# Two transformer layers: latent and sparse attention, then routed experts

A Trainium2 kernel in Tile, and a series of changes to it. Each change is traced through the code, then its result is given.

Each of the two layers projects 512 tokens, runs eight latent-attention heads and eight index-selected heads, normalises, routes every token to two of 16 experts, and combines the results. Matrix products run mostly as high and low float32r parts on the tensor engine into PSUM tags `mm`, `tr` and `pv`; scalar, vector and gpsimd split, mask, normalise and reduce. Most weights stream through six `big` slots and are split into four `hl` slots, while the working tiles share the tags `u4` and `u5`. For each expert a bounds-checked gather fills `xg`, and a scatter writes `ydr`; a conditional block in `overflow` serves tokens beyond 128 per expert. Tile derives every semaphore from the tile accesses and gives each tile its slot at its first write.

## The inputs

The reference program's inputs, by name, type and shape:

~~~text
x: float32 [1, 512, 1024]
w_in: float32 [2, 1024, 1608]
q_norm_g: float32 [2, 384]
w_q_up: float32 [2, 384, 768]
kv_norm_g: float32 [2, 256]
w_uk: float32 [2, 256, 512]
w_uv: float32 [2, 256, 512]
w_o: float32 [2, 1024, 1024]
ln1_g: float32 [2, 1024]
ln1_b: float32 [2, 1024]
router_w: float32 [1024, 16]
router_bias: float32 [16]
w_gate: float32 [2, 16, 1024, 512]
w_up: float32 [2, 16, 1024, 512]
w_down: float32 [2, 16, 512, 1024]
ln2_g: float32 [2, 1024]
ln2_b: float32 [2, 1024]
~~~

## The kernel

This version passes the check below.

~~~python
import numpy as np
from contextlib import ExitStack
import concourse.bass as bass
import concourse.tile as tile
from concourse import mybir
from concourse._compat import with_exitstack
F32 = mybir.dt.float32
BF = mybir.dt.bfloat16
F16 = mybir.dt.float16
F32R = mybir.dt.float32r
I32 = mybir.dt.int32
AF = mybir.ActivationFunctionType
OP = mybir.AluOpType
AX = mybir.AxisListType
L, T, D = 2, 512, 1024
NT = T // 128
NE, FF = 16, 512
ALPHA = (2.0 * L) ** 0.25
CAP = 128
BIG = 1e30
NU4, NU5, NXG, NBIG, NHL = 10, 2, 2, 6, 4
POOL_EVERY = 4
LOWER = 1500
SC_MLA = 96.0 ** -0.5
SC_IDX = 32.0 ** -0.5
SC_IW = 8.0 ** -0.5
T_S, T_IQ, T_DKV, T_KVA, T_QA, T_DQ = 0, 1, 3, 4, 6, 9
N_COLT = 13
_C = {}
_off = 0
for _n, _w in (("id", 128), ("cte", 512), ("cto", 512), ("cm", 512), ("dist", 512),
               ("d0", 128), ("rik", 128), ("rkr", 128), ("rdk", 128), ("ones", 128),
               ("lt", 16), ("gw", 16), ("slot", 128), ("tok2", 4), ("slope", 8)):
    _C[_n] = (_off, _w)
    _off += _w
NCONST = _off
def make_rows():
    t = np.arange(128)[:, None] + 128 * np.arange(NT)[None, :] - 512
    return np.stack([t, 2 * t], axis=1)[..., None].repeat(NE, -1).reshape(128, 2 * NT * NE)
def make_consts():
    c = np.zeros((128, NCONST), np.float32)
    def put(name, a):
        o, w = _C[name]
        c[:, o:o + w] = a
    p = np.arange(128)[:, None]
    j = np.arange(128)[None, :]
    half = 16
    inv = (np.float32(10000.0) ** (-np.arange(half, dtype=np.float32) / np.float32(half))).astype(np.float32)
    ang = (np.arange(T, dtype=np.float32)[None, :] * inv[:, None]).astype(np.float32)
    cos = np.cos(ang).astype(np.float32)
    sin = np.sin(ang).astype(np.float32)
    cos2 = np.concatenate([cos, cos])
    sin2 = np.concatenate([-sin, sin])
    one = np.ones((64, T), np.float32)
    put("id", np.eye(128))
    put("cte", np.concatenate([one, cos2, sin2]))
    put("cto", np.concatenate([cos2, sin2, one]))
    base = p - (np.arange(512)[None, :] - 384)
    put("cm", np.where(base >= 0, 0.0, BIG))
    put("dist", base)
    put("d0", np.where(p >= j, p - j, 1e33))
    put("rik", p == (j % 32))
    put("rkr", (p == 64 + j % 32) | (p == 96 + j % 32))
    put("rdk", p == (j % 64))
    put("ones", 1.0)
    lt = (np.arange(4)[None, :] < np.arange(4)[:, None]).astype(np.float32)
    put("lt", np.broadcast_to(lt.reshape(1, 16), (128, 16)))
    put("gw", np.broadcast_to(np.tile(4.0 - np.arange(4), 4)[None], (128, 16)))
    put("slot", np.broadcast_to(np.arange(128)[None, :] + 1.0, (128, 128)))
    put("tok2", 2 * (p + 128 * np.arange(4)[None, :]))
    put("slope", np.broadcast_to(2.0 ** -(np.arange(8) + 1.0), (128, 8)))
    return c
@with_exitstack
def block_kernel(ctx, tc, xT0, x0, win, wqk, wuv, wo, gvec, lnp, rw, rb, wgu, wdn, consts, stripd, rowsd, out):
    nc = tc.nc
    PS = bass.MemoryType.PSUM
    cst = ctx.enter_context(tc.tile_pool(name="cst", bufs=1))
    big = ctx.enter_context(tc.tile_pool(name="big", bufs=NBIG))
    hlp = ctx.enter_context(tc.tile_pool(name="hlp", bufs=NHL))
    sl = ctx.enter_context(tc.tile_pool(name="sl", bufs=1))
    sm = ctx.enter_context(tc.tile_pool(name="sm", bufs=2))
    psp = ctx.enter_context(tc.tile_pool(name="psp", bufs=1, space=PS))
    drm = ctx.enter_context(tc.tile_pool(name="drm", bufs=1, space=bass.MemoryType.DRAM))
    cn = cst.tile([128, NCONST], F32, name="cn")
    strip = cst.tile([128, 512], BF, name="strip")
    gv = cst.tile([128, L, 21], F32, name="gv")
    rwt = cst.tile([128, 8, NE], F32, name="rwt")
    rbt = cst.tile([128, NE], F32, name="rbt")
    rv = cst.tile([128, 2, NT * NE], F16, name="rv")
    def C(name, a=0, b=None):
        o, w = _C[name]
        return cn[:, o + a:o + (w if b is None else b)]
    ident = C("id")
    def load_consts():
        nc.sync.dma_start(gv, gvec)
        nc.sync.dma_start(cn, consts)
        nc.sync.dma_start(strip, stripd)
        nc.sync.dma_start(rwt, rw)
        nc.sync.dma_start(rv.rearrange("p c m -> p (c m)"), rowsd)
        nc.sync.dma_start(rbt, bass.AP(tensor=rb.tensor, offset=rb.offset, ap=[[0, 128], [1, NE]]))
    XG = [cst.tile([128, D], F32, name=f"xg{i}") for i in range(NXG)]
    for t in XG:
        nc.gpsimd.memset(t, 0.0)
    def u4(name, dt=F32):
        return sl.tile([128, 1024], dt, name=name, tag="u4", bufs=NU4)
    def u4p(name, dt=F32):
        t = u4(name, dt)
        return t[:, :512], t[:, 512:]
    def u5(name):
        return sl.tile([128, 1280], F32, name=name, tag="u5", bufs=NU5)
    def ps(tag):
        return psp.tile([128, 512], F32, name=tag, bufs={"mm": 4, "tr": 2, "pv": 2}[tag])
    def bigt(dt=F32):
        return big.tile([128, 4096], dt, name="big")
    nlo = [0]
    def lo_part(lo, src, hi, sbuf):
        nlo[0] += 1
        e = nc.gpsimd if sbuf and nlo[0] % POOL_EVERY == 0 else nc.vector
        e.tensor_sub(lo, src, hi.bitcast(F32))
    def split(hi, lo, src, sbuf=False):
        nc.scalar.copy(hi, src)
        lo_part(lo, src, hi, sbuf)
    def granule(raw, g):
        t = hlp.tile([128, 2, 1024], F32R, name="hl")
        split(t[:, 0], t[:, 1], raw[:, g * 1024:(g + 1) * 1024], True)
        return t[:, 0], t[:, 1]
    def rsqrt(v, n, tag):
        h = sm.tile([128, n], I32, name=tag + "h")
        nc.vector.tensor_scalar(h, v.bitcast(I32), 1, None, op0=OP.logical_shift_right)
        z = sm.tile([128, n], F32, name=tag + "y")
        nc.vector.tensor_scalar(z.bitcast(I32), h, -1.0, float(0x5f3759df), op0=OP.mult, op1=OP.add)
        for it in range(3):
            a = sm.tile([128, n], F32, name=tag + "a")
            if n == 1:
                nc.vector.scalar_tensor_tensor(a, z, v, z, op0=OP.mult, op1=OP.mult)
            else:
                nc.vector.tensor_mul(a, z, z)
                nc.vector.tensor_mul(a, a, v)
            z2 = sm.tile([128, n], F32, name=tag + "y")
            if it < 2:
                nc.vector.scalar_tensor_tensor(z2, a, (3.0, 12.0)[it], z, op0=OP.subtract, op1=OP.mult)
            else:
                nc.vector.tensor_scalar(a, a, -1.0 / 8192, 3.0 / 32, op0=OP.mult, op1=OP.add)
                nc.vector.tensor_mul(z2, z, a)
            z = z2
        return z
    def layer_norm(z, s0, s1, g, b, out):
        nm = sm.tile([128, 1], F32, name="lnm")
        nc.vector.tensor_scalar(nm, s0, s1, -1.0 / D, op0=OP.add, op1=OP.mult)
        q = sm.tile([128, 1], F32, name="lnq")
        jk = u4("jk")
        nc.scalar.activation(jk, z, AF.Square, bias=nm, accum_out=q)
        nc.vector.scalar_tensor_tensor(out, z, nm, g, op0=OP.add, op1=OP.mult)
        v = sm.tile([128, 1], F32, name="lnv")
        nc.vector.tensor_scalar(v, q, 1.0 / D, 1e-5, op0=OP.mult, op1=OP.add)
        r = rsqrt(v, 1, "ln")
        nc.vector.scalar_tensor_tensor(out, out, r, b, op0=OP.mult, op1=OP.add)
        return nm, r
    def transpose4(src, c0):
        p = ps("tr")
        for k in range(4):
            nc.tensor.transpose(p[:, k * 128:(k + 1) * 128], src[:, c0 + k * 128:c0 + (k + 1) * 128], ident)
        return p
    def ln_params(l, i):
        r = []
        for k in (2 * i, 2 * i + 1):
            t = u4("lnp")
            a = lnp[l, k]
            nc.sync.dma_start(t, bass.AP(tensor=a.tensor, offset=a.offset, ap=[[0, 128], [1, D]]))
            r.append(t)
        return r
    xdr = [drm.tile([T, D], F32, name=f"xdr{l}") for l in range(L)]
    ydr = [drm.tile([2 * T, D], F32, name=f"ydr{l}") for l in range(L)]
    x1d = drm.tile([T, D], F32, name="x1d")
    def mm3(p, wh, wl, xh, xl, first, last):
        n = len(wh)
        for k in range(n):
            nc.tensor.matmul(p, wh[k], xh[k], start=(first and k == 0), stop=False)
            nc.tensor.matmul(p, wh[k], xl[k], start=False, stop=False)
        for k in range(n):
            nc.tensor.matmul(p, wl[k], xh[k], start=False, stop=(last and k == n - 1))
    def load_win(l, s, wraw):
        w = bigt()
        n = min(4, N_COLT - 4 * s) * 1024
        nc.sync.dma_start(w[:, :n], win[l, :, 4 * s * 1024:4 * s * 1024 + n])
        wraw[s] = w
    def attention(l, xh, xl, wraw, x_dram):
        xh = xh.rearrange("p (k t) -> p k t", k=8)
        xl = xl.rearrange("p (k t) -> p k t", k=8)
        def raw(s):
            if s not in wraw:
                load_win(l, s, wraw)
            return wraw[s]
        def proj(ct):
            th, tl = granule(raw(ct // 4), ct % 4)
            if ct + 2 < N_COLT:
                raw((ct + 2) // 4)
            wh = [th[:, k * 128:(k + 1) * 128] for k in range(8)]
            wl = [tl[:, k * 128:(k + 1) * 128] for k in range(8)]
            p = ps("mm")
            mm3(p, wh, wl, [xh[:, k, :] for k in range(8)], [xl[:, k, :] for k in range(8)], True, True)
            return p
        ke, ko = u4p("ke")
        p = proj(T_S)
        S, SR = u4p("S")
        nc.scalar.copy(S, p)
        nc.vector.tensor_mul(SR[64:128], p[64:128], C("cte")[64:128])
        iq = u4p("iq")
        for i in range(2):
            p = proj(T_IQ + i)
            nc.scalar.copy(iq[i], p)
        p = proj(T_DKV)
        dkv, sq2 = u4p("dkv")
        nc.scalar.copy(dkv, p)
        ik4, dk2 = u4p("kk")
        p = ps("mm")
        nc.tensor.matmul(p, C("rik"), S, start=True, stop=True)
        nc.scalar.copy(ik4, p)
        p = ps("mm")
        nc.tensor.matmul(p, C("rkr")[64:128], SR[64:128], start=True, stop=True)
        nc.scalar.copy(ke[64:128], p[64:128])
        nc.scalar.copy(ko[0:64], p[0:64])
        p = ps("mm")
        nc.tensor.matmul(p, C("rdk"), dkv, start=True, stop=True)
        nc.scalar.copy(dk2, p)
        dvt = sm.tile([128, NT, 64], F32, name="dvt", bufs=1)
        iwt = sm.tile([128, NT, 8], F32, name="iwt", bufs=1)
        p = transpose4(dkv, 0)
        nc.scalar.copy(dvt, p.rearrange("p (a b) -> p a b", a=NT)[:, :, 64:128])
        p = transpose4(S, 0)
        nc.scalar.activation(iwt, p.rearrange("p (a b) -> p a b", a=NT)[:, :, 32:40], AF.Copy, scale=SC_IW)
        DDt = u4("dd")
        DD3 = sm.tile([128, 128], F32, name="dd3", bufs=1)
        DD = [[C("d0")], [DDt[:, 0:256]], [DDt[:, 256:640]], [DDt[:, 640:1024], DD3]]
        for i in range(1, NT):
            n = 128 * (i + 1)
            acc, work = u4p("aw")
            rel = None
            for h in range(8):
                p = ps("mm")
                b = 32 * (h % 4)
                nc.tensor.matmul(p[:, :n], iq[h // 4][b:b + 32, i * 128:(i + 1) * 128], ik4[b:b + 32, :n],
                                 start=True, stop=True)
                if h % 2 == 0:
                    rel = u4p("rel")
                r = rel[h % 2]
                nc.scalar.activation(r[:, :n], p[:, :n], AF.Relu, scale=SC_IDX)
                w = iwt[:, i, h:h + 1]
                if h == 0:
                    nc.vector.scalar_tensor_tensor(acc[:, :n], r[:, :n], w, C("cm", 384 - 128 * i),
                                                   op0=OP.mult, op1=OP.subtract)
                else:
                    nc.vector.scalar_tensor_tensor(acc[:, :n], r[:, :n], w, acc[:, :n],
                                                   op0=OP.mult, op1=OP.add)
            keep = tc.cur_priority
            tc.cur_priority = keep + LOWER
            src = acc
            for _ in range(16):
                m8 = sm.tile([128, 8], F32, name="m8")
                nc.vector.max(m8, src[:, :n])
                nc.vector.match_replace(work[:, :n], m8, src[:, :n], -3e38)
                src = work
            nc.vector.tensor_tensor(work[:, :n], work[:, :n], acc[:, :n], op=OP.is_equal)
            o = 0
            for dd in DD[i]:
                w = dd.shape[1]
                nc.vector.scalar_tensor_tensor(dd, work[:, o:o + w], 1e33,
                                               C("dist", 384 - 128 * i + o, 384 - 128 * i + o + w),
                                               op0=OP.mult, op1=OP.add)
                o += w
            tc.cur_priority = keep
        kvg = u4p("kvg")
        sqk = u4p("sqk")
        for i in range(2):
            p = proj(T_KVA + i)
            nc.scalar.activation(kvg[i], p, AF.Copy, scale=gv[:, l, 3 + i:4 + i])
            nc.scalar.activation(sqk[i], p, AF.Square)
        nc.gpsimd.tensor_add(sqk[0], sqk[0], sqk[1])
        qg01 = u4p("qg01")
        qg2, dgt = u4p("qg2")
        qg = [qg01[0], qg01[1], qg2]
        sqq = list(u4p("sqq")) + [sq2]
        for i in range(3):
            p = proj(T_QA + i)
            nc.scalar.activation(qg[i], p, AF.Copy, scale=gv[:, l, i:i + 1])
            nc.scalar.activation(sqq[i], p, AF.Square)
            if i:
                nc.gpsimd.tensor_add(sqq[0], sqq[0], sqq[i])
        p = ps("pv")
        for j, q in enumerate((sqk[0], sqq[0])):
            for t in range(NT):
                nc.tensor.matmul(p[:, j * 4 + t:j * 4 + t + 1], q[:, t * 128:(t + 1) * 128], C("ones", 0, 1),
                                 start=True, stop=True)
        ms = sm.tile([128, 8], F32, name="ms")
        nc.vector.tensor_scalar(ms[:, 0:4], p[:, 0:4], 1.0 / 256, 1e-6, op0=OP.mult, op1=OP.add)
        nc.vector.tensor_scalar(ms[:, 4:8], p[:, 4:8], 1.0 / 384, 1e-6, op0=OP.mult, op1=OP.add)
        rs = rsqrt(ms, 8, "rms")
        bc = []
        for j, f in ((0, 1.0), (1, -SC_MLA)):
            p = ps("pv")
            for t in range(NT):
                dg = dgt[:, t * 128:(t + 1) * 128]
                nc.vector.tensor_scalar(dg, ident, rs[:, j * 4 + t:j * 4 + t + 1], f, op0=OP.mult, op1=OP.mult)
                nc.tensor.matmul(p[:, t * 128:(t + 1) * 128], C("ones"), dg, start=True, stop=True)
            bc.append(p)
        ckv = kvg
        for i in range(2):
            nc.vector.tensor_mul(ckv[i], kvg[i], bc[0])
        cte, cto = u4p("ct")
        nc.vector.tensor_mul(cte, C("cte"), bc[1])
        nc.vector.tensor_mul(cto, C("cto"), bc[1])
        wq = bigt()
        nc.sync.dma_start(wq, wqk[l])
        wqu = wq[:, :3072].rearrange("p (h k m) -> p h k m", h=8, k=3)
        wuk = wq[:, 3072:].rearrange("p (k m) -> p k m", k=2)
        wv = u4("wv").rearrange("p (k m) -> p k m", k=2)
        nc.sync.dma_start(wv, wuv[l])
        dqV = bigt().rearrange("p (a b) -> p a b", a=8)
        for i in range(4):
            p = proj(T_DQ + i)
            nc.scalar.activation(dqV[:, i, :], p, AF.Copy, scale=-0.125)
        for t in range(NT):
            p = ps("mm")
            for k in range(2):
                nc.tensor.matmul(p, ckv[k][:, t * 128:(t + 1) * 128], wv[:, k, :], start=(k == 0), stop=(k == 1))
            nc.scalar.copy(dqV[:, 4 + t, :], p)
        ch, cl = bigt(F32R), bigt(F32R)
        ptb = bigt()
        npt = [0]
        PTO = [0, 512, 896, 1152]
        PO = [0, 128, 384, 768]
        def softmax_T(score, mask):
            o = (npt[0] % 3) * 1280
            npt[0] += 1
            pt = ptb[:, o:o + 1280]
            mn = sm.tile([128, NT], F32, name="mn")
            su = sm.tile([128, NT], F32, name="su")
            P = u5("P")
            for i in range(NT):
                n = 128 * (i + 1)
                p = ps("mm")
                score(p[:, :n], i, n)
                e = P[:, PO[i]:PO[i] + n]
                nc.vector.tensor_tensor_reduce(out=e, in0=p[:, :n], in1=mask(i, n), scale=1.0, scalar=3e38,
                                               op0=OP.add, op1=OP.min, accum_out=mn[:, i:i + 1])
                nc.scalar.activation(e, e, AF.Exp, bias=mn[:, i:i + 1], scale=-1.0, accum_out=su[:, i:i + 1])
            rc = sm.tile([128, NT], F32, name="rc")
            nc.vector.reciprocal(rc, su)
            for i in range(NT):
                n = 128 * (i + 1)
                e = P[:, PO[i]:PO[i] + n]
                nc.vector.tensor_scalar(e, e, rc[:, i:i + 1], None, op0=OP.mult)
            for kb in range(NT):
                p = ps("tr")
                for i in range(kb, NT):
                    nc.tensor.transpose(p[:, (i - kb) * 128:(i - kb + 1) * 128],
                                        P[:, PO[i] + kb * 128:PO[i] + (kb + 1) * 128], ident)
                w = 512 - 128 * kb
                nc.scalar.copy(pt[:, PTO[kb]:PTO[kb] + w], p[:, :w])
            return pt
        def pv(pts, val, j):
            p = ps("pv")
            for kb in range(NT):
                for s in range(2):
                    nc.tensor.matmul(p[s * 64:(s + 1) * 64, kb * 128:], val(s, kb),
                                     pts[s][:, PTO[kb]:PTO[kb] + 512 - 128 * kb],
                                     start=(kb == 0), stop=(kb == NT - 1), skip_group_check=True)
            split(ch[:, j * 512:(j + 1) * 512], cl[:, j * 512:(j + 1) * 512], p)
        for hp in range(4):
            p = ps("mm")
            for k in range(2):
                nc.tensor.matmul(p, wuk[:, k, hp * 128:(hp + 1) * 128], ckv[k], start=(k == 0), stop=(k == 1))
            nc.scalar.copy(ke[0:64], p[0:64])
            nc.scalar.copy(ko[64:128], p[64:128])
            pts = []
            q2 = u4p("q")
            for s in range(2):
                h = 2 * hp + s
                p = ps("mm")
                for k in range(3):
                    nc.tensor.matmul(p, wqu[:, h, k, :], qg[k], start=(k == 0), stop=(k == 2))
                q = q2[s]
                nc.vector.tensor_mul(q, p, cto if s else cte)
                kk = ko if s else ke
                def score(o, i, n):
                    nc.tensor.matmul(o, q[:, i * 128:(i + 1) * 128], kk[:, :n], start=True, stop=True)
                pts.append(softmax_T(score, lambda i, n: C("cm", 384 - 128 * i)))
            pv(pts, lambda s, kb: dqV[:, 4 + kb, (2 * hp + s) * 64:(2 * hp + s + 1) * 64], hp)
        for hp in range(4):
            pts = []
            for s in range(2):
                h = 2 * hp + s
                b = 64 * s
                def score(o, i, n):
                    nc.tensor.matmul(o, dqV[b:b + 64, hp, i * 128:(i + 1) * 128], dk2[b:b + 64, :n],
                                     start=True, stop=True)
                mt = {}
                def mask(i, n):
                    if i % 2 == 0:
                        mt[0] = u4("mh")
                    o = 0 if i % 2 == 0 else 128 * i
                    m = mt[0][:, o:o + n]
                    c = 0
                    for dd in DD[i]:
                        w = dd.shape[1]
                        nc.gpsimd.tensor_tensor(m[:, c:c + w], dd, C("slope", h, h + 1).to_broadcast([128, w]),
                                                op=OP.mult)
                        c += w
                    return m
                pts.append(softmax_T(score, mask))
            pv(pts, lambda s, kb: dvt[:, kb, :], 4 + hp)
        ch = ch.rearrange("p (k t) -> p k t", k=8)
        cl = cl.rearrange("p (k t) -> p k t", k=8)
        wos = []
        for i in range(2):
            w = bigt()
            nc.sync.dma_start(w, wo[l, i])
            if i == 0:
                wos += [granule(w, j) for j in range(4)]
            else:
                for a in range(2):
                    t = bigt(F32R)
                    for b in range(2):
                        th, tl = (t[:, (2 * b + c) * 1024:(2 * b + c + 1) * 1024] for c in range(2))
                        split(th, tl, w[:, (2 * a + b) * 1024:(2 * a + b + 1) * 1024], True)
                        wos.append((th, tl))
        g, b = ln_params(l, 0)
        wgb = sm.tile([128, 8, 2, NE], F32, name="wgb", bufs=1)
        for j in range(2):
            nc.gpsimd.tensor_tensor(wgb[:, :, j, :], rwt,
                                    gv[:, l, 5 + 8 * j:13 + 8 * j][:, :, None].to_broadcast([128, 8, NE]), op=OP.mult)
        p = ps("pv")
        for k in range(8):
            nc.tensor.matmul(p[:, :2 * NE], C("ones"), wgb[:, k], start=(k == 0), stop=(k == 7))
        c01 = sm.tile([128, 2 * NE], F32, name="c01", bufs=1)
        nc.scalar.copy(c01, p[:, :2 * NE])
        pre = {("gu", 0): load_gu(l, 0)}
        R = route_tiles()
        lg = sm.tile([128, NT * NE], F32, name="lg", bufs=1)
        for t in range(NT):
            lastt = t == NT - 1
            z = u4("z")
            nc.sync.dma_start(z, x_dram[t * 128:(t + 1) * 128, :])
            ss = sm.tile([128, 2], F32, name="lns")
            pp = [ps("mm"), ps("mm")]
            for ii in ((0,), (1,)) if lastt else ((0, 1),):
                for k in range(8):
                    wh, wl = wos[k]
                    xa, xb = (x[:, k, t * 128:(t + 1) * 128] for x in (ch, cl))
                    for x, w, first, last in ((xa, wh, k == 0, False), (xa, wl, False, False), (xb, wh, False, k == 7)):
                        for i in ii:
                            nc.tensor.matmul(pp[i], x, w[:, i * 512:(i + 1) * 512], start=first, stop=last)
            if lastt:
                pre["gu", 1] = load_gu(l, 1)
            xt = u4p("xt")
            pl = ps("pv")
            for i in range(2):
                zi = z[:, i * 512:(i + 1) * 512]
                nc.vector.scalar_tensor_tensor(zi, zi, ALPHA, pp[i], op0=OP.mult, op1=OP.add,
                                               accum_out=ss[:, i:i + 1])
            x1 = u4("x1")
            nm, rs = layer_norm(z, ss[:, 0:1], ss[:, 1:2], g, b, x1)
            st = (nc.sync if t >= 2 else nc.scalar).dma_start(xdr[l][t * 128:(t + 1) * 128, :], x1)
            for i in range(2):
                nc.scalar.copy(xt[i], transpose4(z, 512 * i))
                for k in range(4 * i, 4 * i + 4):
                    nc.tensor.matmul(pl[:, :NE], xt[i][:, (k % 4) * 128:(k % 4 + 1) * 128], wgb[:, k, 0, :],
                                     start=(k == 0), stop=(k == 7))
            lt = lg[:, t * NE:(t + 1) * NE]
            nc.vector.scalar_tensor_tensor(lt, c01[:, :NE], nm, pl[:, :NE], op0=OP.mult, op1=OP.add)
            nc.vector.scalar_tensor_tensor(lt, lt, rs, c01[:, NE:], op0=OP.mult, op1=OP.add)
            if t == NT - 2:
                route(R, lg, 0, NT - 1)
        with tc.issue_after(st.ins):
            pre["wd", 0] = load_wd(l, 0)
            pre["gu", 2] = load_gu(l, 2)
        route(R, lg, NT - 1, NT)
        return R, pre
    def load_gu(l, e):
        ws = []
        for k in range(2):
            w = bigt()
            nc.sync.dma_start(w, wgu[l, e, :, 4096 * k:4096 * (k + 1)])
            ws.append(w)
        return ws
    def load_wd(l, e):
        w = bigt()
        nc.sync.dma_start(w, wdn[l, e])
        return w
    def route_tiles():
        W = NT * NE
        R = {n: sm.tile([128, W], F32, name="r_" + n, bufs=1) for n in ("pos", "a2", "gm")}
        R["sel"] = sm.tile([128, W], BF, name="r_sel", bufs=1)
        R["gates"] = sm.tile([128, 2 * NT], F32, name="r_gates", bufs=1)
        R["cmi"] = sm.tile([128, 1], I32, name="r_cmi", bufs=1)
        R["rv"] = sm.tile([128, NT * NE], F16, name="r_rv", bufs=1)
        R["scr"] = u4("route")
        R["o"] = 0
        return R
    def route(R, lg, ta, tb):
        n = tb - ta
        W = n * NE
        cs = slice(ta * NE, tb * NE)
        def st(m=W):
            t = R["scr"][:, R["o"]:R["o"] + m]
            R["o"] += m
            return t
        def tok(t):
            return t.rearrange("p (t e) -> p t e", t=n)
        def v4(t):
            return t.rearrange("p (g a b) -> p g a b", a=4, b=4)
        def v16(t):
            return t.rearrange("p (g a) -> p g a", a=16)
        G = 4 * n
        gm = R["gm"][:, cs]
        sel = R["sel"][:, cs]
        bia = st()
        nc.scalar.activation(gm, lg[:, cs], AF.Tanh, scale=0.5)
        nc.vector.tensor_scalar(gm, gm, 0.5, 0.5, op0=OP.mult, op1=OP.add)
        nc.vector.tensor_add(tok(bia), tok(gm), rbt[:, None, :].to_broadcast([128, n, NE]))
        b4 = bia.rearrange("p (g j) -> p g j", j=4)
        pr = st(G * 6).rearrange("p (g j) -> p g j", j=6)
        nc.vector.tensor_add(pr[:, :, 0:3], b4[:, :, 0:3], b4[:, :, 1:4])
        nc.vector.tensor_add(pr[:, :, 3:5], b4[:, :, 0:2], b4[:, :, 2:4])
        nc.vector.tensor_add(pr[:, :, 5:6], b4[:, :, 0:1], b4[:, :, 3:4])
        gs = st(G)
        nc.vector.reduce_max(gs, pr, axis=AX.X)
        gs4 = gs.rearrange("p (t g) -> p t g", t=n)
        mx = st(n)
        nc.vector.reduce_max(mx, gs4, axis=AX.X)
        ge = st(G)
        ge4 = ge.rearrange("p (t g) -> p t g", t=n)
        nc.vector.tensor_tensor(ge4, gs4, mx[:, :, None].to_broadcast([128, n, 4]), op=OP.is_equal)
        nc.vector.tensor_mul(ge, ge, C("gw", 0, G))
        nc.vector.reduce_max(mx, ge4, axis=AX.X)
        nc.vector.tensor_tensor(ge4, ge4, mx[:, :, None].to_broadcast([128, n, 4]), op=OP.is_equal)
        t1, t2 = st(4 * W), st(4 * W)
        lt = C("lt")[:, None, :].to_broadcast([128, G, 16])
        bj = b4[:, :, :, None].to_broadcast([128, G, 4, 4])
        bi = b4[:, :, None, :].to_broadcast([128, G, 4, 4])
        nc.vector.tensor_tensor(v4(t1), bi, bj, op=OP.is_ge)
        nc.vector.tensor_tensor(v4(t2), bi, bj, op=OP.is_gt)
        nc.vector.tensor_mul(v16(t1), v16(t1), lt)
        nc.vector.tensor_max(t1, t1, t2)
        rk = st()
        nc.vector.reduce_sum(rk, t1.rearrange("p (a b) -> p a b", b=4), axis=AX.X)
        nc.vector.scalar_tensor_tensor(sel.rearrange("p (g j) -> p g j", j=4), rk.rearrange("p (g j) -> p g j", j=4),
                                       1.5, ge[:, :, None].to_broadcast([128, G, 4]), op0=OP.is_lt, op1=OP.mult)
        pc = ps("pv")
        for t in range(ta, tb):
            o = (t - ta) * NE
            for u in range(t + 1):
                nc.tensor.matmul(pc[:, o:o + NE], strip[:, 128:256] if u < t else strip[:, 0:128],
                                 R["sel"][:, u * NE:(u + 1) * NE], start=(u == 0), stop=(u == t))
        nc.vector.tensor_mul(R["pos"][:, cs], pc[:, :W], sel)
        R["t1"] = t1
    def route_rest(R):
        W = NT * NE
        sel, gm, a2 = R["sel"], R["gm"], R["a2"]
        scr = u4("route2")
        t1, ws = scr[:, :4 * W], scr[:, 4 * W:4 * W + NT]
        def tok(t):
            return t.rearrange("p (t e) -> p t e", t=NT)
        lt = C("lt")[:, None, :].to_broadcast([128, 16, 16])
        s4 = sel.rearrange("p (g j) -> p g j", j=4)
        nc.vector.tensor_tensor(t1.rearrange("p (g a b) -> p g a b", a=4, b=4),
                                s4[:, :, None, :].to_broadcast([128, 16, 4, 4]),
                                s4[:, :, :, None].to_broadcast([128, 16, 4, 4]), op=OP.mult)
        t16 = t1.rearrange("p (g a) -> p g a", a=16)
        nc.vector.tensor_mul(t16, t16, lt)
        nc.vector.reduce_sum(a2, t1.rearrange("p (a b) -> p a b", b=4), axis=AX.X)
        nc.vector.tensor_add(R["rv"], rv[:, 1], a2)
        cmx = scr[:, 4 * W + NT:4 * W + NT + 1]
        nc.vector.reduce_max(cmx, R["pos"], axis=AX.X)
        pm = ps("tr")
        nc.tensor.transpose(pm[0:1, 0:128], cmx, ident)
        cm1 = scr[:, 4 * W + NT + 1:4 * W + NT + 2]
        nc.vector.reduce_max(cm1[0:1], pm[0:1, 0:128], axis=AX.X)
        nc.vector.tensor_copy(R["cmi"][0:1], cm1[0:1])
        nc.vector.tensor_mul(gm, gm, sel)
        nc.vector.reduce_sum(ws, tok(gm), axis=AX.X)
        nc.vector.reciprocal(ws, ws)
        nc.vector.scalar_tensor_tensor(tok(gm), tok(gm), 0.5, ws[:, :, None].to_broadcast([128, NT, NE]),
                                       op0=OP.mult, op1=OP.mult)
        t2 = scr[:, 5 * W:6 * W]
        nc.vector.tensor_mul(t1[:, :W], gm, a2)
        nc.vector.reduce_sum(R["gates"][:, NT:], tok(t1[:, :W]), axis=AX.X)
        nc.vector.tensor_sub(t2, gm, t1[:, :W])
        nc.vector.reduce_sum(R["gates"][:, :NT], tok(t2), axis=AX.X)
    def silu_mul(h, pg, pu):
        nc.scalar.activation(h, pg, AF.Tanh, scale=0.5)
        nc.vector.scalar_tensor_tensor(h, h, 1.0, pg, op0=OP.add, op1=OP.mult)
        nc.vector.tensor_mul(h, h, pu)
    def ffn_plain(l, e, xg):
        def piece(w, k):
            t = u4("wp")
            nc.sync.dma_start(t, w[l, bass.ds(e, 1), :, k * 1024:(k + 1) * 1024].rearrange("o p m -> p (o m)"))
            return t
        xt = u4p("xt")
        for i in range(2):
            nc.scalar.copy(xt[i], transpose4(xg, 512 * i))
        pg, pu = ps("mm"), ps("mm")
        for k in range(8):
            lhs = xt[k // 4][:, (k % 4) * 128:(k % 4 + 1) * 128]
            w = piece(wgu, k)
            nc.tensor.matmul(pg, lhs, w[:, :FF], start=(k == 0), stop=(k == 7))
            nc.tensor.matmul(pu, lhs, w[:, FF:], start=(k == 0), stop=(k == 7))
        h, hT = u4p("h")
        silu_mul(h, pg, pu)
        nc.scalar.copy(hT, transpose4(h, 0))
        py = [ps("pv"), ps("pv")]
        for k in range(4):
            w = piece(wdn, k)
            for i in range(2):
                nc.tensor.matmul(py[i], hT[:, k * 128:(k + 1) * 128], w[:, i * 512:(i + 1) * 512],
                                 start=(k == 0), stop=(k == 3))
        for i in range(2):
            nc.scalar.copy(xg[:, i * 512:(i + 1) * 512], py[i])
    def experts(l, r, pre):
        scat = []
        st = {}
        def fetch(e):
            oh = sm.tile([128, NT, 128], F16, name="oh")
            pos = r["pos"].rearrange("p (t e) -> p t e", t=NT)[:, :, e:e + 1]
            nc.vector.tensor_tensor(oh, C("slot")[:, None, :].to_broadcast([128, NT, 128]),
                                    pos.to_broadcast([128, NT, 128]), op=OP.is_equal)
            ii = sm.tile([128, 2], I32, name="ii", bufs=4)
            xg = XG[e % NXG]
            st[e] = dict(xg=xg, ii=ii, oh=oh)
            index(e, 0)
            nc.gpsimd.indirect_dma_start(out=xg, out_offset=None, in_=xdr[l],
                                         in_offset=bass.IndirectOffsetOnAxis(ap=ii[:, 0:1], axis=0),
                                         bounds_check=T - 1, oob_is_err=False)
        def index(e, j):
            p = ps("pv")
            for t in range(NT):
                m = (r["rv"] if j else rv[:, 0])[:, t * NE + e:t * NE + e + 1]
                nc.tensor.matmul(p[:, 0:1], st[e]["oh"][:, t, :], m, start=(t == 0), stop=(t == NT - 1))
            nc.vector.tensor_scalar(st[e]["ii"][:, j:j + 1], p[:, 0:1], (512.0, 1024.0)[j], None, op0=OP.add)
        def rows_T(e, i):
            if i == 0:
                st[e]["x"] = u4("xh", F32R), u4("xl", F32R)
            xh, xl = st[e]["x"]
            p = transpose4(st[e]["xg"], 512 * i)
            split(xh[:, i * 512:(i + 1) * 512], xl[:, i * 512:(i + 1) * 512], p)
        def gate_up(e, between):
            xh, xl = st[e]["x"]
            pg, pu = ps("mm"), ps("mm")
            for k in range(8):
                if k in between:
                    between[k]()
                wh, wl = granule(pre["gu", e][k // 4], k % 4)
                a, b = xh[:, k * 128:(k + 1) * 128], xl[:, k * 128:(k + 1) * 128]
                for x, w, last in ((a, wh, False), (b, wh, False), (a, wl, k == 7)):
                    nc.tensor.matmul(pg, x, w[:, :512], start=(k == 0 and x is a and w is wh), stop=last)
                    nc.tensor.matmul(pu, x, w[:, 512:], start=(k == 0 and x is a and w is wh), stop=last)
            h = u4("h")[:, :512]
            silu_mul(h, pg, pu)
            st[e]["h"] = h
        def h_T(e):
            p = transpose4(st[e]["h"], 0)
            hh, hl = u4p("hT", F32R)
            split(hh, hl, p)
            st[e]["hT"] = (hh, hl)
        def down(e):
            hh, hl = st[e]["hT"]
            py = [ps("pv"), ps("pv")]
            for k in range(4):
                wh, wl = granule(pre["wd", e], k)
                a, b = hh[:, k * 128:(k + 1) * 128], hl[:, k * 128:(k + 1) * 128]
                for x, w, last in ((a, wh, False), (b, wh, False), (a, wl, k == 3)):
                    for i in range(2):
                        nc.tensor.matmul(py[i], x, w[:, i * 512:(i + 1) * 512],
                                         start=(k == 0 and x is a and w is wh), stop=last)
            y = u4("y")
            for i in range(2):
                nc.scalar.copy(y[:, i * 512:(i + 1) * 512], py[i])
            s = nc.gpsimd.indirect_dma_start(out=ydr[l], in_=y, in_offset=None,
                                             out_offset=bass.IndirectOffsetOnAxis(ap=st[e]["ii"][:, 1:2], axis=0),
                                             bounds_check=2 * T - 1, oob_is_err=False)
            for o in scat:
                tc.declare_no_dep(s.ins, o.ins, reason="rows of other tokens")
            scat.append(s)
        fetch(0)
        fetch(1)
        route_rest(r)
        index(0, 1)
        index(1, 1)
        overflow(l, r)
        rows_T(0, 0)
        rows_T(0, 1)
        for e in range(NE):
            between = {}
            if e:
                between[2] = lambda: h_T(e - 1)
            if e + 1 < NE:
                between[5] = lambda: rows_T(e + 1, 0)
                between[6] = lambda: rows_T(e + 1, 1)
            if e + 2 < NE:
                between[7] = lambda: (fetch(e + 2), index(e + 2, 1))
            gate_up(e, between)
            if e:
                down(e - 1)
            if e + 1 < NE and ("wd", e + 1) not in pre:
                pre["wd", e + 1] = load_wd(l, e + 1)
            if e + 3 < NE:
                pre["gu", e + 3] = load_gu(l, e + 3)
        gb = ln_params(l, 1)
        wraw = {}
        if l + 1 < L:
            for i in range(2):
                load_win(l + 1, i, wraw)
        h_T(NE - 1)
        down(NE - 1)
        return gb, wraw
    def overflow(l, r):
        cnt = nc.values_load(r["cmi"][0:1, 0:1], min_val=0, max_val=T,
                             skip_runtime_bounds_check_because="a count of at most T tokens")
        od = drm.tile([NE, 128, NT], F32, name=f"od{l}")
        with tc.If(cnt > CAP):
            W = NT * NE
            scr = u4("oscr")
            ov, de = scr[:, :W], scr[:, W:2 * W]
            om = scr[:, 2 * W:3 * W].rearrange("p (e m) -> p e m", e=NE)
            nc.vector.tensor_scalar(ov, r["pos"], float(CAP) + 0.5, None, op0=OP.is_gt)
            d3 = de.rearrange("p (t e) -> p t e", t=NT)
            nc.vector.tensor_add(d3, r["a2"].rearrange("p (t e) -> p t e", t=NT),
                                 C("tok2")[:, :, None].to_broadcast([128, NT, NE]))
            nc.vector.tensor_scalar(de, de, -4096.0, None, op0=OP.add)
            nc.vector.tensor_mul(de, de, ov)
            nc.vector.tensor_scalar(de, de, 4096.0, None, op0=OP.add)
            nc.vector.tensor_copy(om, de.rearrange("p (t e) -> p e t", t=NT))
            nc.sync.dma_start(od.rearrange("e p m -> p e m"), om)
            with tc.For_i(0, NE, 1) as e:
                oe = sm.tile([128, NT], F32, name="o_oe", bufs=1)
                nc.sync.dma_start(oe, od[bass.ds(e, 1)].rearrange("o p m -> p (o m)"))
                oi = sm.tile([128, NT], I32, name="o_oi", bufs=1)
                nc.vector.tensor_copy(oi, oe)
                for t in range(NT):
                    xr = u4("xr")
                    nc.sync.dma_start(xr, xdr[l][t * 128:(t + 1) * 128, :])
                    ffn_plain(l, e, xr)
                    nc.gpsimd.indirect_dma_start(out=ydr[l],
                                                 out_offset=bass.IndirectOffsetOnAxis(ap=oi[:, t:t + 1], axis=0),
                                                 in_=xr, in_offset=None, bounds_check=2 * T - 1, oob_is_err=False)
    def combine(l, r, g, b):
        last = l == L - 1
        xh, xl = (None, None) if last else (bigt(F32R), bigt(F32R))
        ga = r["gates"]
        ys, xs = [], []
        for t in range(NT):
            xr = u4("xr")
            nc.sync.dma_start(xr, xdr[l][t * 128:(t + 1) * 128, :])
            xs.append(xr)
        for t in range(NT):
            if t % 2 == 0:
                yt = bigt()
            y = yt[:, (t % 2) * 2048:(t % 2 + 1) * 2048]
            nc.sync.dma_start(y, ydr[l][2 * t * 128:2 * (t + 1) * 128, :].rearrange("(p a) d -> p (a d)", a=2))
            ys.append(y)
        for t in range(NT):
            z, y0, y1 = xs[t], ys[t][:, :D], ys[t][:, D:]
            g0, g1 = ga[:, t:t + 1], ga[:, NT + t:NT + t + 1]
            nc.scalar.mul(z, z, ALPHA)
            if t == 0:
                nc.vector.scalar_tensor_tensor(z, y0, g0, z, op0=OP.mult, op1=OP.add)
            else:
                nc.scalar.activation(y0, y0, AF.Copy, scale=g0)
                nc.gpsimd.tensor_add(z, z, y0)
            ss = sm.tile([128, 1], F32, name="cs")
            nc.vector.scalar_tensor_tensor(z, y1, g1, z, op0=OP.mult, op1=OP.add, accum_out=ss)
            layer_norm(z, ss, 0.0, g, b, z)
            if last:
                nc.scalar.dma_start(out[t * 128:(t + 1) * 128, :], z)
            else:
                nc.scalar.dma_start(x1d[t * 128:(t + 1) * 128, :], z)
                for i in range(2):
                    p = transpose4(z, 512 * i).rearrange("p (a b) -> p a b", a=4)
                    c = (slice(None), slice(4 * i, 4 * i + 4), slice(t * 128, (t + 1) * 128))
                    split(xh.rearrange("p (k t) -> p k t", k=8)[c], xl.rearrange("p (k t) -> p k t", k=8)[c], p)
        return xh, xl
    xf, xh, xl = bigt(), bigt(F32R), bigt(F32R)
    w0 = bigt()
    for i in range(4):
        c = slice(i * 1024, (i + 1) * 1024)
        nc.sync.dma_start(xf[:, c], xT0[:, c])
        nc.sync.dma_start(w0[:, c], win[0, :, c])
        split(xh[:, c], xl[:, c], xf[:, c], True)
    load_consts()
    src = x0
    wraw = {0: w0}
    for l in range(L):
        r, pre = attention(l, xh, xl, wraw, src)
        (g, b), wraw = experts(l, r, pre)
        xh, xl = combine(l, r, g, b)
        src = x1d
def layouts(a):
    c = np.ascontiguousarray
    x = a["x"].reshape(T, D)
    w = a["w_in"]
    qa, kva, kr, dq, dk, dv, iq, ik, iw = np.split(w, np.cumsum([384, 256, 32, 512, 64, 64, 256, 32]), axis=2)
    sw = np.concatenate([kr[:, :, 16:], kr[:, :, :16]], axis=2)
    pad = np.zeros((L, D, 24), w.dtype)
    cols = np.concatenate([ik, iw, pad, kr, sw, iq, dk, dv, kva, qa, dq], axis=2)
    win = c(cols.reshape(L, 8, 128, N_COLT, 128).transpose(0, 2, 3, 1, 4)).reshape(L, 128, N_COLT * 1024)
    q = a["w_q_up"].reshape(L, 384, 8, 96)
    heads = []
    for h in range(8):
        nope, rope = q[:, :, h, :64], q[:, :, h, 64:]
        swap = np.concatenate([rope[..., 16:], rope[..., :16]], axis=2)
        heads.append(np.concatenate([rope, swap, nope] if h % 2 else [nope, rope, swap], axis=2))
    wqu = np.stack(heads, axis=2).reshape(L, 3, 128, 8, 128).transpose(0, 2, 3, 1, 4).reshape(L, 128, 3072)
    wuk = a["w_uk"].reshape(L, 2, 128, 512).transpose(0, 2, 1, 3).reshape(L, 128, 1024)
    gv = np.concatenate([a["q_norm_g"].reshape(L, 3, 128), a["kv_norm_g"].reshape(L, 2, 128),
                         a["ln1_g"].reshape(L, 8, 128), a["ln1_b"].reshape(L, 8, 128)], axis=1)
    lnp = np.stack([a["ln1_g"], a["ln1_b"], a["ln2_g"], a["ln2_b"]], axis=1)
    gu = np.concatenate([a["w_gate"].reshape(L, NE, 8, 128, FF), a["w_up"].reshape(L, NE, 8, 128, FF)], axis=4)
    return {
        "xT0": c(x.T.reshape(8, 128, T).transpose(1, 0, 2)).reshape(128, 8 * T),
        "x0": c(x),
        "win": win,
        "wqk": c(np.concatenate([wqu, wuk], axis=2)),
        "wuv": c(a["w_uv"].reshape(L, 2, 128, 512).transpose(0, 2, 1, 3)),
        "wo": c(a["w_o"].reshape(L, 2, 4, 128, D).transpose(0, 1, 3, 2, 4)).reshape(L, 2, 128, 4096),
        "gvec": c(gv.transpose(2, 0, 1)),
        "lnp": c(lnp),
        "rw": c(a["router_w"].reshape(8, 128, NE).transpose(1, 0, 2)),
        "rb": c(a["router_bias"].reshape(1, NE)),
        "wgu": c(gu.transpose(0, 1, 3, 2, 4)).reshape(L, NE, 128, 8 * 1024),
        "wdn": c(a["w_down"].reshape(L, NE, 4, 128, D).transpose(0, 1, 3, 2, 4)).reshape(L, NE, 128, 4096),
        "consts": make_consts(),
        "stripd": (np.arange(512)[None, :] >= np.arange(128)[:, None]).astype(mybir.dt.np(BF)),
        "rowsd": make_rows().astype(mybir.dt.np(F16)),
    }
def kernel(**inputs):
    import concourse.bacc as bacc
    from concourse.bass_utils import run_bass_kernel_spmd
    nc = bacc.Bacc("TRN2", target_bir_lowering=False, num_devices=1)
    arrays = layouts({k: np.asarray(v) for k, v in inputs.items()})
    args = [nc.dram_tensor(n, v.shape, mybir.dt.from_np(v.dtype), kind="ExternalInput").ap()
            for n, v in arrays.items()]
    args.append(nc.dram_tensor("out_0_dram", (1, T, D), F32, kind="ExternalOutput").ap()
                .rearrange("b t d -> (b t) d"))
    with tile.TileContext(nc) as tc:
        block_kernel(tc, *args)
    r = run_bass_kernel_spmd(nc, [arrays], core_ids=[0])
    return r.results[0]["out_0_dram"]
~~~

## The check

Each version is built for the chip and then run in the instruction-level simulator with its race detector on. The run must end, and the outputs must be finite and agree with the reference within bounds. A version can fail by a data race (a PSUM bank conflict among them), a semaphore race, a deadlock, NaN or inf, wrong values, a read of memory that it has not written, or a refusal by the build. The simulator fills memory that was never written with NaN and refuses most reads of bytes that still belong to an earlier tile. Tile gives a tile its slot at its first write; tiles of one tag take their slots in the order in which the code first writes them, while other ready work may be reordered; a deadlock over slots is found when the kernel is built.

## Change 1, to the kernel above

~~~diff
--- before.py
+++ after.py
@@ -18,7 +18,7 @@
 ALPHA = (2.0 * L) ** 0.25
 CAP = 128
 BIG = 1e30
-NU4, NU5, NXG, NBIG, NHL = 10, 2, 2, 6, 4
+NU4, NU5, NBIG, NHL = 12, 2, 6, 4
 POOL_EVERY = 4
 LOWER = 1500
 SC_MLA = 96.0 ** -0.5
@@ -98,9 +98,6 @@
         nc.sync.dma_start(rwt, rw)
         nc.sync.dma_start(rv.rearrange("p c m -> p (c m)"), rowsd)
         nc.sync.dma_start(rbt, bass.AP(tensor=rb.tensor, offset=rb.offset, ap=[[0, 128], [1, NE]]))
-    XG = [cst.tile([128, D], F32, name=f"xg{i}") for i in range(NXG)]
-    for t in XG:
-        nc.gpsimd.memset(t, 0.0)
     def u4(name, dt=F32):
         return sl.tile([128, 1024], dt, name=name, tag="u4", bufs=NU4)
     def u4p(name, dt=F32):
@@ -161,13 +158,15 @@
         for k in range(4):
             nc.tensor.transpose(p[:, k * 128:(k + 1) * 128], src[:, c0 + k * 128:c0 + (k + 1) * 128], ident)
         return p
+    last_load, last_mask = [None], [None]
     def ln_params(l, i):
         r = []
-        for k in (2 * i, 2 * i + 1):
-            t = u4("lnp")
-            a = lnp[l, k]
-            nc.sync.dma_start(t, bass.AP(tensor=a.tensor, offset=a.offset, ap=[[0, 128], [1, D]]))
-            r.append(t)
+        with tc.issue_after(last_load[0]):
+            for k in (2 * i, 2 * i + 1):
+                t = u4("lnp")
+                a = lnp[l, k]
+                nc.sync.dma_start(t, bass.AP(tensor=a.tensor, offset=a.offset, ap=[[0, 128], [1, D]]))
+                r.append(t)
         return r
     xdr = [drm.tile([T, D], F32, name=f"xdr{l}") for l in range(L)]
     ydr = [drm.tile([2 * T, D], F32, name=f"ydr{l}") for l in range(L)]
@@ -182,7 +181,7 @@
     def load_win(l, s, wraw):
         w = bigt()
         n = min(4, N_COLT - 4 * s) * 1024
-        nc.sync.dma_start(w[:, :n], win[l, :, 4 * s * 1024:4 * s * 1024 + n])
+        last_load[0] = nc.sync.dma_start(w[:, :n], win[l, :, 4 * s * 1024:4 * s * 1024 + n]).ins
         wraw[s] = w
     def attention(l, xh, xl, wraw, x_dram):
         xh = xh.rearrange("p (k t) -> p k t", k=8)
@@ -275,7 +274,7 @@
             p = proj(T_KVA + i)
             nc.scalar.activation(kvg[i], p, AF.Copy, scale=gv[:, l, 3 + i:4 + i])
             nc.scalar.activation(sqk[i], p, AF.Square)
-        nc.gpsimd.tensor_add(sqk[0], sqk[0], sqk[1])
+        anchor = nc.gpsimd.tensor_add(sqk[0], sqk[0], sqk[1]).ins
         qg01 = u4p("qg01")
         qg2, dgt = u4p("qg2")
         qg = [qg01[0], qg01[1], qg2]
@@ -310,11 +309,12 @@
         nc.vector.tensor_mul(cte, C("cte"), bc[1])
         nc.vector.tensor_mul(cto, C("cto"), bc[1])
         wq = bigt()
-        nc.sync.dma_start(wq, wqk[l])
+        last_load[0] = nc.sync.dma_start(wq, wqk[l]).ins
         wqu = wq[:, :3072].rearrange("p (h k m) -> p h k m", h=8, k=3)
         wuk = wq[:, 3072:].rearrange("p (k m) -> p k m", k=2)
         wv = u4("wv").rearrange("p (k m) -> p k m", k=2)
-        nc.sync.dma_start(wv, wuv[l])
+        with tc.issue_after(last_load[0]):
+            nc.sync.dma_start(wv, wuv[l])
         dqV = bigt().rearrange("p (a b) -> p a b", a=8)
         for i in range(4):
             p = proj(T_DQ + i)
@@ -403,8 +403,10 @@
                     c = 0
                     for dd in DD[i]:
                         w = dd.shape[1]
-                        nc.gpsimd.tensor_tensor(m[:, c:c + w], dd, C("slope", h, h + 1).to_broadcast([128, w]),
-                                                op=OP.mult)
+                        with tc.issue_after(anchor):
+                            last_mask[0] = nc.gpsimd.tensor_tensor(m[:, c:c + w], dd,
+                                                                   C("slope", h, h + 1).to_broadcast([128, w]),
+                                                                   op=OP.mult)
                         c += w
                     return m
                 pts.append(softmax_T(score, mask))
@@ -414,7 +416,7 @@
         wos = []
         for i in range(2):
             w = bigt()
-            nc.sync.dma_start(w, wo[l, i])
+            last_load[0] = nc.sync.dma_start(w, wo[l, i]).ins
             if i == 0:
                 wos += [granule(w, j) for j in range(4)]
             else:
@@ -452,6 +454,7 @@
                             nc.tensor.matmul(pp[i], x, w[:, i * 512:(i + 1) * 512], start=first, stop=last)
             if lastt:
                 pre["gu", 1] = load_gu(l, 1)
+                pre["xg"] = xg_tile(), xg_tile()
             xt = u4p("xt")
             pl = ps("pv")
             for i in range(2):
@@ -476,6 +479,11 @@
             pre["gu", 2] = load_gu(l, 2)
         route(R, lg, NT - 1, NT)
         return R, pre
+    def xg_tile():
+        t = u5("xg")[:, :D]
+        with tc.issue_after(last_mask[0].ins):
+            nc.gpsimd.memset(t, 0.0)
+        return t
     def load_gu(l, e):
         ws = []
         for k in range(2):
@@ -485,7 +493,7 @@
         return ws
     def load_wd(l, e):
         w = bigt()
-        nc.sync.dma_start(w, wdn[l, e])
+        last_load[0] = nc.sync.dma_start(w, wdn[l, e]).ins
         return w
     def route_tiles():
         W = NT * NE
@@ -625,7 +633,7 @@
             nc.vector.tensor_tensor(oh, C("slot")[:, None, :].to_broadcast([128, NT, 128]),
                                     pos.to_broadcast([128, NT, 128]), op=OP.is_equal)
             ii = sm.tile([128, 2], I32, name="ii", bufs=4)
-            xg = XG[e % NXG]
+            xg = pre["xg"][e % 2]
             st[e] = dict(xg=xg, ii=ii, oh=oh)
             index(e, 0)
             nc.gpsimd.indirect_dma_start(out=xg, out_offset=None, in_=xdr[l],
@@ -750,7 +758,8 @@
         ys, xs = [], []
         for t in range(NT):
             xr = u4("xr")
-            nc.sync.dma_start(xr, xdr[l][t * 128:(t + 1) * 128, :])
+            with tc.issue_after(last_load[0]):
+                nc.sync.dma_start(xr, xdr[l][t * 128:(t + 1) * 128, :])
             xs.append(xr)
         for t in range(NT):
             if t % 2 == 0:
~~~

The change replaces XG with two zeroed u5 tiles per layer, raises NU4 to 12, and queues small loads, masks and memsets behind earlier instructions with tc.issue_after. Two things are to be checked: whether the u5 slots pass from P to xg and back without a circular wait, and whether every instruction in last_load[0] can issue without needing a load queued behind it.

`softmax_T` writes 16 `P` tiles per layer, then the two `xg` tiles follow on the two u5 slots, each using 1024 of 1280 columns. The memsets need the last two `P` tiles released. That release needs scores, masks, exponentials and transposes that are all traced earlier, so those masks stand ahead on gpsimd; `anchor`, earlier still, needs no mask. The `xg` tiles are last read by `rows_T` for experts 14 and 15, which take `tr` and u4 tiles but no u5 tile. `overflow` uses no u5 tile either, so layer 1's first `P` gets its slot.

Each `last_load[0]` instruction fills a `big` tile. The `wqk` load, ahead of `wv`, reuses a slot of a consumed input (`xf` or a `yt`) or of a consumed weight slice. Besides each other, the two `wo` loads meet four live tiles of six: `ch`, `cl`, `ptb`, `dqV`. `load_wd(l, 15)` meets three: two gate-up halves and one down tile. Besides each other, the two `load_win` loads at the end of `experts` meet one, expert 15's down tile. Every slot they need is freed by work traced before the queued `wv`, `lnp` or `xr` load.

Dropping `XG` frees 8192 bytes per partition, exactly what two more u4 slots take.

Verdict: it passes the check.

Result: the version passed the check.

## Change 2, to the kernel above

~~~diff
--- before.py
+++ after.py
@@ -161,13 +161,15 @@
         for k in range(4):
             nc.tensor.transpose(p[:, k * 128:(k + 1) * 128], src[:, c0 + k * 128:c0 + (k + 1) * 128], ident)
         return p
+    last_load, last_mask = [None], [None]
     def ln_params(l, i):
         r = []
-        for k in (2 * i, 2 * i + 1):
-            t = u4("lnp")
-            a = lnp[l, k]
-            nc.sync.dma_start(t, bass.AP(tensor=a.tensor, offset=a.offset, ap=[[0, 128], [1, D]]))
-            r.append(t)
+        with tc.issue_after(last_load[0]):
+            for k in (2 * i, 2 * i + 1):
+                t = u4("lnp")
+                a = lnp[l, k]
+                nc.sync.dma_start(t, bass.AP(tensor=a.tensor, offset=a.offset, ap=[[0, 128], [1, D]]))
+                r.append(t)
         return r
     xdr = [drm.tile([T, D], F32, name=f"xdr{l}") for l in range(L)]
     ydr = [drm.tile([2 * T, D], F32, name=f"ydr{l}") for l in range(L)]
@@ -182,7 +184,7 @@
     def load_win(l, s, wraw):
         w = bigt()
         n = min(4, N_COLT - 4 * s) * 1024
-        nc.sync.dma_start(w[:, :n], win[l, :, 4 * s * 1024:4 * s * 1024 + n])
+        last_load[0] = nc.sync.dma_start(w[:, :n], win[l, :, 4 * s * 1024:4 * s * 1024 + n]).ins
         wraw[s] = w
     def attention(l, xh, xl, wraw, x_dram):
         xh = xh.rearrange("p (k t) -> p k t", k=8)
~~~

The change records the latest load_win DMA in last_load[0] and queues the DMAs of ln_params behind it with tc.issue_after. Two things are to be checked: whether last_load[0] holds an already traced instruction at every call of ln_params, and whether that load can get its big slot without waiting on anything that needs the lnp tiles.

`load_win` runs from `proj` through `raw((ct + 2) // 4)`: slice 1 at `ct` 2, slice 2 at 6, slice 3 at 10. Layer 1's slices 0 and 1 are loaded at the end of layer 0's `experts`, after that function's `ln_params(l, 1)`. So all four calls of `ln_params` find slice 3 of their own layer in `last_load[0]`. It is traced already, never `None`, and on the sync engine like the `lnp` loads.

In layer 0 the `big` tiles are first written in the order `xf`, slice 0, `xh`, `xl`, slices 1 and 2, `wq`, `dqV`, slice 3. With six slots, the last three take those of `xf` and slices 0 and 1. Their readers are the opening splits and the granules of `ct` 0 to 7, all traced before slice 3. In layer 1 `combine`'s two `yt` tiles and slices 0 and 1 free the four slots for slice 2, `wq`, `dqV` and slice 3.

None of that work reads an `lnp` tile queued behind that slice 3. The edge fixes issue order only; Tile's own waits still guard the `lnp` data.

Verdict: it passes the check.

Result: the version passed the check.

## Change 3, on top of change 1

~~~diff
--- before.py
+++ after.py
@@ -429,6 +429,7 @@
         g, b = ln_params(l, 0)
         wgb = sm.tile([128, 8, 2, NE], F32, name="wgb", bufs=1)
         for j in range(2):
+          with tc.issue_after(anchor):
             nc.gpsimd.tensor_tensor(wgb[:, :, j, :], rwt,
                                     gv[:, l, 5 + 8 * j:13 + 8 * j][:, :, None].to_broadcast([128, 8, NE]), op=OP.mult)
         p = ps("pv")
@@ -480,7 +481,7 @@
         route(R, lg, NT - 1, NT)
         return R, pre
     def xg_tile():
-        t = u5("xg")[:, :D]
+        t = u4("xg")
         with tc.issue_after(last_mask[0].ins):
             nc.gpsimd.memset(t, 0.0)
         return t
~~~

The change moves the two xg tiles from the u5 slots to the u4 slots and queues the wgb products behind anchor. Two things are to be checked: whether the twelve u4 slots suffice, in first-write order, while both xg tiles stay live through experts, and whether the gpsimd order set by anchor and last_mask[0] agrees with every slot and data wait.

`xg_tile()` is called twice in the last turn of the output loop, so both tiles take u4 slots in `attention`. `fetch(0)` and `fetch(1)` gather into them ahead of `overflow(l, r)`, and `rows_T` reads them behind it. Across `overflow` at most 10 of the 12 slots are free. The body of `with tc.If(cnt > CAP):` writes one `oscr` and, for each of four `t`, one `xr`, one `xt`, eight `wp`, one `h` and four more `wp`: 1 + 4 × 15 = 61 u4 tiles, which use all twelve slots. A conditional block is scheduled as one unit, so it starts only with twelve free.

The two missing slots come back after the `rows_T` calls for experts 14 and 15. From the first call on, the `tr` tile and the `xh` of `rows_T` are first written behind the body's own `tr` and u4 tiles, hence behind the block. The circle is closed; `gate_up(0)` then fills the four `hl` slots and its fifth granule waits.

The gpsimd edges add nothing: `anchor` and `last_mask[0]` are traced earlier and need neither `wgb` nor `xg`.

Verdict: it deadlocks.

Result: the version deadlocked.

~~~text
DeadlockException: Deadlock detected!
Tile hl_2795 (needed by I-2796, InstTensorCopy from kernel.py::118) is waiting for a slot of tag 'hl' (without tag= or offset=, a tile's tag is its name) of pool 'hlp' (bufs=4); all of that tag's slots are held by hl_2759, hl_2768, hl_2777, hl_2786.
Tile oh_3134 (needed by I-3135, InstTensorTensor from kernel.py::634) is waiting for a slot of tag 'oh' (without tag= or offset=, a tile's tag is its name) of pool 'sm' (bufs=2); all of that tag's slots are held by oh_2838, oh_2964.
Tile oscr_2389 (needed by I-2388, BassTileConditionalBlock from kernel.py::729) is waiting for a slot of tag 'u4' of pool 'sl' (bufs=12); only 2 of that tag's slots are held (by xg_2238, xg_2240), but this control-flow block can't start until as many are free as its body uses.
[cut]
~~~
